# Transformer layer with NSA, gated linear and MoBA attention branches, feed-forward

A Trainium2 kernel in raw Bass, and a series of changes to it. Each change is traced through the code, then its result is given.

Weight chunks arrive by DMA into the `raw` slots and are split into high and low parts, so that `three` forms each product from three matmuls. The softmax attention runs over 96 units, each one a branch, a head and a query tile, in a software pipeline of steps. In a step TensorE scores one unit, transposes an older one and multiplies a still older one by its values; VectorE adds the bias and takes the maximum, ScalarE exponentiates, GpSimd scales, and ScalarE and VectorE alternate in copying transposes into `pT`. Score, transpose and output banks rotate, as do eight slots of `sc`. Semaphores such as `s_full`, `s_max`, `s_prob`, `t_full`, `t_out`, `pv_done` and `head_lo` count finished units or heads and order the reuse of banks and buffers.

## The inputs

The reference program's inputs, by name, type and shape:

~~~text
x: float32 [1, 512, 1024]
rel_bias: float32 [32, 16]
norm_mix_pre: float32 [1, 1024]
norm_mix_post: float32 [1, 1024]
norm_ffn_pre: float32 [1, 1024]
norm_ffn_post: float32 [1, 1024]
w_in: float32 [1, 1024, 7464]
nsa_pe_k: float32 [1, 32, 64]
nsa_pe_v: float32 [1, 32, 64]
nsa_cmp_k_w1: float32 [1, 2048, 64]
nsa_cmp_k_w2: float32 [1, 64, 64]
nsa_cmp_v_w1: float32 [1, 2048, 64]
nsa_cmp_v_w2: float32 [1, 64, 64]
gla_gate_w2: float32 [1, 16, 256]
gla_gate_b: float32 [1, 256]
gla_norm: float32 [1, 128]
w_branch_a: float32 [1, 512, 1024]
w_branch_b: float32 [1, 512, 1024]
w_branch_c: float32 [1, 512, 1024]
w_out: float32 [1, 1024, 1024]
w_ffn_in: float32 [1, 1024, 5632]
w_ffn_out: float32 [1, 2816, 1024]
~~~

## The kernel

This version passes the check below. Parts that the changes do not touch are left out, as marked.

~~~python
from contextlib import ExitStack
import numpy as np
import concourse.bass as bass
from concourse import mybir
F32 = mybir.dt.float32
F32R = mybir.dt.float32r
BF16 = mybir.dt.bfloat16
U16 = mybir.dt.uint16
U8 = mybir.dt.uint8
ALU = mybir.AluOpType
ACT = mybir.ActivationFunctionType
AX = mybir.AxisListType
P = 128
SEQ, D = 512, 1024
NT = SEQ // P
KD = D // P
HID = 2816
NF = HID // P
EPS = 1e-6
MASKED = -1e30
CHUNK = 1024
RAW_SLOTS, SPLIT_SLOTS = 4, 2
A_Q, A_KC, A_VC, A_KS, A_VS, A_KW, A_VW, A_G = 0, 512, 640, 768, 896, 1024, 1152, 1280
B_Q, B_K, B_V, B_R, B_LR = 1304, 1560, 1816, 2328, 2840
C_Q, C_K, C_V, M_G = 2856, 3368, 3880, 4392
STRAIGHT = ([("ag", 0), ("blr", 0), ("bq", 0), ("bq", 1), ("bk", 0), ("bk", 1)]
            + [("bv", j) for j in range(4)] + [("br", j) for j in range(4)]
            + [("kc", 0), ("vc", 0), ("w1k", 0), ("w1k", 1), ("w1v", 0), ("w1v", 1), ("ks", 0), ("kw", 0)]
            + [("nv", 0), ("nv", 1)] + [("aq", j) for j in range(4)]
            + [("cq", j) for j in range(4)] + [("ck", j) for j in range(4)] + [("cv", j) for j in range(4)])
C_MERGE = len(STRAIGHT)
C_OUT = C_MERGE + 8 * 6
C_FIN = C_OUT + 8
C_FOUT = C_FIN + 2 * NF
N_CHUNKS = C_FOUT + NF
WIDTH = {"ag": KD * 24, "blr": KD * 16}
FIRST_MOBA = STRAIGHT.index(("cq", 0))
CMP_BACK = FIRST_MOBA + 3
# ... lines 39 to 42 left out
SBUF_BASE = 16512
LEVELS = [64, 32, 16, 8, 4, 2, 1]
def single_bank_chunks():
    index, n = {}, 0
    for c, (kind, j) in enumerate(STRAIGHT):
        if kind in ("bv", "br", "nv", "cv"):
            continue
        if kind in ("w1k", "w1v") and j == 1:
            index[c] = n - 1
            continue
        index[c] = n
        n += 1
    return index
SINGLE = single_bank_chunks()
TM_USE = {"bv": 0, "br": 1, "ot": 2, "nv": 3, "cv": 4}
AUX = (["lrT", "z0", "z1", "bT0", "bT1"] + [f"lv{l}_{t}" for l in range(8) for t in range(NT)]
       + ["kd0", "kd1", "o0", "s0", "o1", "s1", "o2", "s2", "o3", "cmp"])
AUX_AT = {name: i for i, name in enumerate(AUX)}
NSA_UNITS = [(br, 4 * g + p, i) for p in range(4) for g in range(2) for i in range(NT) for br in ("s", "w")]
MOBA_UNITS = [("m", h, i) for h in range(8) for i in range(NT)]
UNITS = NSA_UNITS + MOBA_UNITS
N_NSA = len(NSA_UNITS)
T_LAG, PV_LAG = 4, 6
STEPS = len(UNITS) + PV_LAG + 1
def program(nc, wpack, small_d, rows_d, onehot_d, mask_d, x_d, out_d):
    ctx = ExitStack()
    with ctx:
        def sem(name):
            return ctx.enter_context(nc.semaphore(name))
        bank = [ctx.enter_context(nc.psum_tensor(f"bank{i}", [P, 512], F32)) for i in range(8)]
        def at(kib, name, shape, dt=F32):
            return nc.alloc_sbuf_tensor_at(name, shape, dt, offset=int(SBUF_BASE + kib * 1024))
        hh = at(0, "h_hi", [P, KD, SEQ], F32R)
        hl = at(16, "h_lo", [P, KD, SEQ], F32R)
        raw = at(32, "w_raw", [P, RAW_SLOTS, CHUNK])
        wh = at(48, "w_hi", [P, SPLIT_SLOTS, CHUNK], F32R)
        wl = at(56, "w_lo", [P, SPLIT_SLOTS, CHUNK], F32R)
        small = at(64, "small", [P, S_END])
        ident = at(67, "ident", [P, P])
        tri = at(67.5, "tri", [P, P])
        lmask = at(106, "lmask", [P, 8, P], U16)
        gate = at(69, "gate", [P, NT, 24])
# ... lines 85 to 89 left out
        band = at(88, "band", [P, 16, 256])
        fullb = at(104, "fullb", [P, 2, 512])
        ghid = at(104, "ghid", [64, 6, P])
        cmpb = at(108, "cmpb", [P, NT, 8, 32])
# ... lines 94 to 102 left out
        akl = at(132, "ak_lo", [P, 2, SEQ], F32R)
        av = at(136, "av", [P, NT, 256])
        kxh = at(140, "kx_hi", [P, 2, 32, 32], F32R)
        kxl = at(148, "kx_lo", [P, 2, 32, 32], F32R)
        gq = at(156, "gq", [P, 1024])
        gk = at(160, "gk", [P, 1024])
        gv = at(164, "gv", [P, NT, 512])
        gr = at(172, "gr", [P, NT, 512])
        gz = at(180, "gz", [P, 1024])
        zz = at(184, "zz", [P, 2, 1024])
        bT = at(192, "bT", [P, 1024])
        attnT = at(196, "attnT", [P, NT, 4, P])
        state = at(204, "state", [P, 2, 256])
        lr = at(206, "lr", [P, NT, 16])
        ebl = at(206.5, "ebl", [P, 8])
        pcs = at(188, "pcs", [P, NT * 8, 32])
        pcT = at(192, "pcT", [P, NT, 256])
        sc = at(164, "sc", [P, 8, 512])
        pT = at(188, "pT", [P, 2, 512])
        oah = at(112, "oa_hi", [P, 4, SEQ], F32R)
        oal = at(120, "oa_lo", [P, 4, SEQ], F32R)
        ckh = at(204, "ck_hi", [P, 32], F32R)
        ckl = at(204.125, "ck_lo", [P, 32], F32R)
        cvv = at(204.25, "cvv", [P, 2, 64])
        ast = at(204.75, "ast", [P, 8, 4])
        cst = at(205, "cst", [P, 4, 32])
        cqh = at(140, "cq_hi", [P, 4, SEQ], F32R)
        cql = at(148, "cq_lo", [P, 4, SEQ], F32R)
        kmh = at(180, "ckey_hi", [P, 4, SEQ], F32R)
        kml = at(196, "ckey_lo", [P, 4, SEQ], F32R)
        cv = at(156, "cv", [P, NT, 512])
        och = at(140, "oc_hi", [P, 4, SEQ], F32R)
        ocl = at(148, "oc_lo", [P, 4, SEQ], F32R)
        meh = at(156, "me_hi", [P, KD, SEQ], F32R)
        mel = at(172, "me_lo", [P, KD, SEQ], F32R)
        sig = at(188, "sig", [P, 2, SEQ])
        mrg = at(192, "mrg", [P, 2, SEQ])
# ... lines 140 to 175 left out
        hid_u, hid_e, hid_ready, cmp_ready = sem("hid_u"), sem("hid_e"), sem("hid_ready"), sem("cmp_ready")
        cs_full, cs_sub, cs_exp, cs_prob, cs_tr, cs_T = (sem("cs_full"), sem("cs_sub"), sem("cs_exp"),
                                                         sem("cs_prob"), sem("cs_tr"), sem("cs_T"))
        bias_ready, s_full, s_max, s_exp = sem("bias_ready"), sem("s_full"), sem("s_max"), sem("s_exp")
        s_rcp, s_prob, t_full, pv_done = sem("s_rcp"), sem("s_prob"), sem("t_full"), sem("pv_done")
        t_out = [sem("t_out_act"), sem("t_out_dve")]
        head_hi, head_lo = sem("head_hi"), sem("head_lo")
        d_sig, d_free, d_acc, d_mh, d_ml = sem("d_sig"), sem("d_free"), sem("d_acc"), sem("d_mh"), sem("d_ml")
# ... lines 184 to 191 left out
        def landed(eng, slot, turn):
            eng.wait_ge(w_in[slot], 16 * (turn + 1))
        def lo_split(eng, c):
            if c < C_MERGE:
                eng.wait_ge(w_lo_pool, c + 1)
            else:
                eng.wait_ge(w_lo_dve, c + 1 - C_MERGE)
        def single_out(eng, c):
            eng.wait_ge(s_free[SINGLE[c] % 2], SINGLE[c] // 2 + 1)
        def tile_done(eng, c, group, t):
            if t < NT - 1:
                eng.wait_ge(tm_done, 3 * group + t + 1)
            else:
                eng.wait_ge(w_used, c + 1)
        def y_tile_done(eng, t):
            if t < NT - 1:
                eng.wait_ge(y_full, t + 1)
            else:
                eng.wait_ge(w_used, C_OUT + 8)
        def aux_full(eng, name):
            eng.wait_ge(aux_done, AUX_AT[name] + 1)
        def aux_out(eng, name):
            eng.wait_ge(aux_free[AUX_AT[name] % 2], AUX_AT[name] // 2 + 1)
        def aux_bank(name):
            return bank[6 + AUX_AT[name] % 2]
        def single_bank(c):
            return bank[4 + SINGLE[c] % 2]
        def slot_of(kind, j=0):
            return STRAIGHT.index((kind, j))
        def qkv(u):
            br, h, i = UNITS[u]
            if br == "m":
                b, p = 64 * (h % 2), h // 2
                return (cqh[b:b + 64, p], cql[b:b + 64, p], kmh[b:b + 64, p], kml[b:b + 64, p],
                        cv[:, :, 64 * h:64 * h + 64])
            g, p, s = h // 4, h % 4, 0 if br == "s" else 1
            b = 64 * g
            return (aqh[b:b + 64, p], aql[b:b + 64, p], akh[b:b + 64, s], akl[b:b + 64, s],
                    av[:, :, 128 * s + 64 * g:128 * s + 64 * g + 64])
        def head_of(u):
            if u < N_NSA:
                return u // 8, u % 8 == 0, u % 8 == 7
            return 8 + (u - N_NSA) // 4, u % 4 == 0, u % 4 == 3
        def bias_head(n):
            return UNITS[8 * n][1] if n < 8 else n
        def output_bank(n):
            b = 64 * (n % 2)
            return bank[4 + n % 2][b:b + 64, :]
        def head_rows(n):
            hi_, lo_ = (oah, oal) if n < 8 else (och, ocl)
            b, p = 64 * (n % 2), n % 8 // 2
            return hi_[b:b + 64, p, :], lo_[b:b + 64, p, :]
        def level_view(ap, s):
            return ap.rearrange("p (n u s) -> p n u s", u=2, s=s)
        def transposed_hi(sa, t):
            for half in range(2):
                sa.wait_ge(n_T, 2 * t + half + 1)
                sa.activation(hh[:, 4 * half:4 * half + 4, P * t:P * t + P],
                              bank[4 * half + t][:, :].rearrange("p (k c) -> p k c", k=4),
                              ACT.Copy).then_inc(n_hi, 1)
        def attention_act(sa):
            for u in range(STEPS):
                if u < len(UNITS):
                    n = P * (UNITS[u][2] + 1)
                    sa.wait_ge(s_max, u + 1)
                    sa.activation(sc[:, u % 8, 0:n], sc[:, u % 8, 0:n], ACT.Exp, bias=ast[:, u % 8, 0:1],
                                  scale=-1.0, accum_out=ast[:, u % 8, 1:2]).then_inc(s_exp, 1)
                v = u - T_LAG
                if 0 <= v < len(UNITS) and v % 2 == 0:
                    n = P * (UNITS[v][2] + 1)
                    sa.wait_ge(t_full, v + 1)
                    if v >= 2:
                        sa.wait_ge(pv_done, v - 1)
                    sa.activation(pT[:, 0, 0:n], bank[2][:, 0:n], ACT.Copy).then_inc(t_out[0], 1)
                v = u - PV_LAG - 1
                if 0 <= v < len(UNITS) and head_of(v)[2]:
                    n = head_of(v)[0]
                    sa.wait_ge(pv_done, v + 1)
                    sa.activation(head_rows(n)[0], output_bank(n), ACT.Copy).then_inc(head_hi, 1)
        def transposed_lo(ve, t):
            for half in range(2):
                ve.wait_ge(n_hi, 2 * t + half + 1)
                ve.tensor_tensor(hl[:, 4 * half:4 * half + 4, P * t:P * t + P],
                                 bank[4 * half + t][:, :].rearrange("p (k c) -> p k c", k=4),
                                 hh[:, 4 * half:4 * half + 4, P * t:P * t + P].bitcast(F32),
                                 ALU.subtract).then_inc(n_lo, 1)
        def compressed_scores(ve, link):
            for t in range(NT):
                ve.wait_ge(cs_full, t // 2 + 1)
                ins = ve.tensor_tensor(pcs[:, 8 * t:8 * t + 8, :], bank[6 + t // 2][:, 256 * (t % 2):256 * (t % 2) + 256]
                                       .rearrange("p (h n) -> p h n", h=8), cmpb[:, t, :, :], ALU.add)
                link(ins)
# ... lines 284 to 294 left out
                                  gate[:, :, :].rearrange("p t (h b) -> p t h b", b=3)[:, :, :, 0], ALU.mult))
            ve.tensor_tensor(pcs[:, :, :], pcs[:, :, :], cst[:, 3, :].unsqueeze(2).broadcast_to([P, 32, 32]),
                             ALU.mult).then_inc(cs_prob, 1)
        def attention_dve(ve, link):
            def full_bias(n):
                h = bias_head(n)
                ve.tensor_copy(fullb[:, n % 2, 0:256], band[:, h, 0:1].broadcast_to([P, 256])).then_inc(bias_ready, 1)
                ve.tensor_copy(fullb[:, n % 2, 256:512], band[:, h, :]).then_inc(bias_ready, 1)
            full_bias(0)
            for u in range(STEPS):
                if u < len(UNITS):
                    n = P * (UNITS[u][2] + 1)
                    k, first, _ = head_of(u)
                    ve.wait_ge(s_full, u + 1)
                    if u >= 8:
                        ve.wait_ge(t_full, u - 7)
                    if first:
                        ve.wait_ge(bias_ready, 2 * k + 2)
                    ve.tensor_tensor_reduce(sc[:, u % 8, 0:n], bank[u % 2][:, 0:n], fullb[:, k % 2, 512 - n:512],
                                            -1.0, 3e38, ALU.add, ALU.min, ast[:, u % 8, 0:1]).then_inc(s_max, 1)
                    if first and k + 1 < 16:
                        if k > 0:
                            ve.wait_ge(s_max, u)
                        full_bias(k + 1)
                v = u - 1
                if 0 <= v < len(UNITS):
                    br, h, i = UNITS[v]
                    ve.wait_ge(s_exp, v + 1)
                    if br == "m":
                        ve.reciprocal(ast[:, v % 8, 2:3], ast[:, v % 8, 1:2]).then_inc(s_rcp, 1)
                    else:
                        g = 3 * h + (1 if br == "s" else 2)
                        link(ve.reciprocal(ast[:, v % 8, 3:4], ast[:, v % 8, 1:2]))
                        ve.tensor_tensor(ast[:, v % 8, 2:3], ast[:, v % 8, 3:4], gate[:, i, g:g + 1],
                                         ALU.mult).then_inc(s_rcp, 1)
                v = u - T_LAG
                if 0 <= v < len(UNITS) and v % 2 == 1:
                    n = P * (UNITS[v][2] + 1)
                    ve.wait_ge(t_full, v + 1)
                    if v >= 2:
                        ve.wait_ge(pv_done, v - 1)
                    ve.tensor_copy(pT[:, 1, 0:n], bank[3][:, 0:n]).then_inc(t_out[1], 1)
                    if v == len(UNITS) - 1:
                        ve.wait_ge(t_out[0], len(UNITS) // 2)
                        ve.engine_nop().then_inc(d_free, 2)
                v = u - PV_LAG - 1
                if 0 <= v < len(UNITS) and head_of(v)[2]:
                    n = head_of(v)[0]
                    hi_, lo_ = head_rows(n)
                    ve.wait_ge(head_hi, n + 1)
                    ve.tensor_tensor(lo_, output_bank(n), hi_.bitcast(F32), ALU.subtract).then_inc(head_lo, 1)
        def compressed_scores_pe(te, three, other_rows):
            te.wait_ge(cmp_ready, 8)
            single_out(te, slot_of("aq", 3))
            single_out(te, slot_of("aq", 2))
            for k in range(2):
                for h in range(8):
                    if h == 4:
                        other_rows(last)
                    for t in (2 * k, 2 * k + 1):
                        r = slice(64 * (h // 4), 64 * (h // 4) + 64)
                        cols = slice(t * P, t * P + P)
                        at_ = 256 * (t % 2) + 32 * h
                        last = three(bank[6 + k][:, at_:at_ + 32], aqh[r, h % 4, cols], aql[r, h % 4, cols],
                                     ckh[r, :], ckl[r, :], True, True)
                last.then_inc(cs_full, 1)
        def compressed_transposes(te):
            te.wait_ge(cs_prob, 1)
            for k in range(2):
                for t in range(2 * k, 2 * k + 2):
                    for g in range(2):
                        last = te.transpose(bank[6 + k][:, (2 * (t % 2) + g) * P:(2 * (t % 2) + g) * P + P],
                                            pcs[:, 8 * t + 4 * g:8 * t + 4 * g + 4, :].rearrange("p h n -> p (h n)"),
                                            ident[:, :])
                last.then_inc(cs_tr, 1)
        def attention_pe(te, mm, three):
            for t in range(NT):
                te.wait_ge(tm_free[t], 5)
            single_out(te, slot_of("ck", 3))
            single_out(te, slot_of("ck", 2))
            for u in range(STEPS):
                if u < len(UNITS):
                    br, h, i = UNITS[u]
                    qh, ql, kh, kl, _ = qkv(u)
                    n, cols = P * (i + 1), slice(P * i, P * i + P)
                    if u >= 2:
                        te.wait_ge(s_max, u - 1)
                    three(bank[u % 2][:, 0:n], qh[:, cols], ql[:, cols], kh[:, 0:n], kl[:, 0:n], True,
                          True).then_inc(s_full, 1)
                v = u - T_LAG
                if 0 <= v < len(UNITS):
                    te.wait_ge(s_prob, v + 1)
                    if v >= 2:
                        te.wait_ge(t_out[v % 2], v // 2)
                    for j in range(UNITS[v][2] + 1):
                        last = te.transpose(bank[2 + v % 2][:, P * j:P * j + P], sc[:, v % 8, P * j:P * j + P],
                                            ident[:, :])
                    last.then_inc(t_full, 1)
                v = u - PV_LAG
                if 0 <= v < len(UNITS):
                    br, h, i = UNITS[v]
                    values = qkv(v)[4]
                    n, first, _ = head_of(v)
                    if first and n >= 2:
                        te.wait_ge(head_lo, n - 1)
                    if v == 1:
                        te.wait_ge(cs_T, 2)
                    te.wait_ge(t_out[v % 2], v // 2 + 1)
                    out = output_bank(n)[:, P * i:P * i + P]
                    for j in range(i + 1):
                        last = mm(out, values[:, j, :], pT[:, v % 2, P * j:P * j + P], start=j == 0 and br != "w",
                                  stop=j == i and br == "m", skip_group_check=True)
                    if br == "w":
                        g, r = h // 4, 32 * (h % 4)
                        last = mm(out, cvv[r:r + 32, g, :], pcT[r:r + 32, i, g * P:g * P + P], start=False, stop=True,
                                  skip_group_check=True)
                    last.then_inc(pv_done, 1)
        @block.sync
        def _(sp):
            sp.dma_start(small[:, :], small_d[:, :]).then_inc(small_in, 16)
            for t in range(NT):
                sp.dma_start(xs[:, t, :], x_d[t * P:(t + 1) * P, :]).then_inc(x_in[t], 16)
            sp.dma_start(wpre[:, :], rows_d[0, :, :]).then_inc(wpre_in, 16)
            def fetch(c):
                if c >= RAW_SLOTS:
                    sp.wait_ge(w_hi, c - RAW_SLOTS + 1)
                    lo_split(sp, c - RAW_SLOTS)
                sp.dma_start(raw[:, c % RAW_SLOTS, :], wpack[c, :, :]).then_inc(w_in[c % RAW_SLOTS], 16)
            first = C_MERGE + 2 * RAW_SLOTS
            for c in range(first):
                fetch(c)
            sp.wait_ge(s_max, len(UNITS))
            sp.dma_start(xr[:, :, :], x_d.rearrange("(t p) d -> p t d", p=P)).then_inc(xr_in, 16)
            sp.dma_start(wpost[:, :], rows_d[1, :, :]).then_inc(posts_in, 16)
# ... lines 429 to 444 left out
        def _(pool):
# ... lines 446 to 456 left out
            def lo(c):
                s, b = c % RAW_SLOTS, c % SPLIT_SLOTS
                n = WIDTH.get(STRAIGHT[c][0], CHUNK)
                landed(pool, s, c // RAW_SLOTS)
                pool.wait_ge(w_hi, c + 1)
                pool.tensor_tensor(wl[:, b, 0:n], raw[:, s, 0:n], wh[:, b, 0:n].bitcast(F32),
                                   ALU.subtract).then_inc(w_lo_pool, 1)
            def scale(u):
                n = P * (UNITS[u][2] + 1)
                pool.wait_ge(s_rcp, u + 1)
                pool.wait_ge(s_exp, u + 1)
                pool.tensor_tensor(sc[:, u % 8, 0:n], sc[:, u % 8, 0:n],
                                   ast[:, u % 8, 2:3].broadcast_to([P, n]), ALU.mult).then_inc(s_prob, 1)
            lo(0)
            lo(1)
            for c in range(C_MERGE):
# ... lines 473 to 475 left out
                if 0 <= k < NT:
                    pool.wait_ge(o_ms, k + 1)
                    pool.tensor_tensor(stat[:, 32 + 4 * k:36 + 4 * k], stat[:, 16 + 4 * k:20 + 4 * k],
                                       minus_half[:, 0:4], ALU.pow).then_inc(o_rstd, 1)
            for u in range(len(UNITS)):
                scale(u)
            for t in range(NT):
# ... lines 483 to 493 left out
        def _(sa):
            sa.dma_start(onehot[:, :].bitcast(U16), onehot_d[:, :]).then_inc(onehot_in, 16)
            sa.dma_start(lmask[:, :, :], mask_d[:, :, :]).then_inc(mask_in, 16)
            def hi(c):
                s, b = c % RAW_SLOTS, c % SPLIT_SLOTS
                n = WIDTH.get(STRAIGHT[c][0], CHUNK) if c < C_MERGE else CHUNK
                landed(sa, s, c // RAW_SLOTS)
                if c >= SPLIT_SLOTS:
                    sa.wait_ge(w_used, c - SPLIT_SLOTS + 1)
                sa.activation(wh[:, b, 0:n], raw[:, s, 0:n], ACT.Copy).then_inc(w_hi, 1)
            sa.wait_ge(small_in, 16)
            for i in range(10):
                sa.wait_ge(table_full, i + 1)
                ps = bank[i % 8]
                if i < 2:
                    for k in range(2):
                        ins = sa.activation(cmpb[:, 2 * i + k].rearrange("p h n -> p n h"),
                                            ps[:, 256 * k:256 * k + 256].rearrange("p (n h) -> p n h", h=8),
                                            ACT.Copy)
                else:
                    ins = sa.activation(band[:, :, 32 * (i - 2):32 * (i - 1)].rearrange("p h c -> p c h"),
                                        ps[:, :].rearrange("p (c h) -> p c h", h=16), ACT.Copy)
                ins.then_inc(table_out, 1)
                if i in (4, 6):
# ... lines 518 to 524 left out
            for k in range(KD):
                sa.wait_ge(xT_full, k + 1)
                sa.activation(hh[:, k, :], bank[k][:, :], ACT.Copy).then_inc(h_hi, 1)
            def prep_exp(l):
                sa.wait_ge(e_ready, 2 * l + 2)
                sa.activation(zz[:, l % 2, :], zz[:, l % 2, :], ACT.Exp).then_inc(ex_ready, 1)
            for c in range(C_MERGE):
# ... lines 532 to 540 left out
                elif kind == "bq":
                    sa.activation(gq[:, 512 * j:512 * j + 512], ps[:, :], ACT.Copy, scale=0.125).then_inc(done, 1)
                elif kind == "bk":
                    sa.activation(gk[:, 512 * j:512 * j + 512], ps[:, :], ACT.Copy).then_inc(done, 1)
                elif kind in ("kc", "vc"):
                    kv = 0 if kind == "kc" else 1
                    sa.activation(kxh[:, kv, 0:16, 0:31],
                                  ps[:, 0:496].rearrange("p (n l) -> p l n", l=16), ACT.Copy).then_inc(s_hi, 1)
                    sa.activation(kxh[:, kv, 16:32, 0:31],
                                  ps[:, 16:512].rearrange("p (n l) -> p l n", l=16), ACT.Copy).then_inc(s_hi, 1)
                    sa.activation(kxh[:, kv, :, 31], small[:, (S_PEK, S_PEV)[kv]:(S_PEK, S_PEV)[kv] + 32],
                                  ACT.Copy).then_inc(pe_col, 1)
                elif kind in ("ks", "kw"):
                    sa.activation(akh[:, 0 if kind == "ks" else 1, :], ps[:, :], ACT.Copy).then_inc(s_hi, 1)
                elif kind in ("aq", "cq"):
                    sa.activation((aqh if kind == "aq" else cqh)[:, j, :], ps[:, :], ACT.Copy,
                                  scale=0.125).then_inc(s_hi, 1)
                elif kind == "ck":
                    sa.activation(kmh[:, j, :], ps[:, :], ACT.Copy).then_inc(s_hi, 1)
                elif kind == "bv" and j == 3:
                    for t in range(NT):
                        tile_done(sa, c, 0, t)
                        sa.activation(gv[:, t, :], bank[t][:, :], ACT.Copy).then_inc(tm_free[t], 1)
                elif kind == "br" and j == 3:
                    for t in range(NT):
                        tile_done(sa, c, 1, t)
                        sa.activation(gr[:, t, :], bank[t][:, :], ACT.Exp, scale=-1.0).then_inc(tm_exp, 1)
                elif kind == "nv" and j == 1:
                    for t in range(NT):
                        tile_done(sa, c, 2, t)
                        sa.activation(av[:, t, :], bank[t][:, 0:256], ACT.Copy).then_inc(tm_free[t], 1)
                elif kind == "cv" and j == 3:
                    for t in range(NT):
                        tile_done(sa, c, 3, t)
                        sa.activation(cv[:, t, :], bank[t][:, :], ACT.Copy).then_inc(tm_free[t], 1)
                if c == 3:
                    aux_out(sa, "z0")
# ... lines 578 to 583 left out
                if c == 5:
                    for p in range(2):
                        aux_full(sa, f"bT{p}")
                        sa.activation(bT[:, 512 * p:512 * p + 512], aux_bank(f"bT{p}")[:, :],
                                      ACT.Copy).then_inc(aux_free[AUX_AT[f"bT{p}"] % 2], 1)
                if 6 <= c < 13:
                    prep_exp(c - 6)
# ... lines 591 to 597 left out
                if c == 15:
                    for k in range(2):
                        aux_full(sa, f"kd{k}")
                        sa.activation(gz[:, 512 * k:512 * k + 512], aux_bank(f"kd{k}")[:, :],
                                      ACT.Copy).then_inc(aux_free[AUX_AT[f"kd{k}"] % 2], 1)
                if 16 <= c < 20:
                    t = c - 16
# ... lines 605 to 608 left out
                if c == 20:
                    for t in range(NT):
                        sa.wait_ge(ot_full, t + 1)
                        sa.activation(obh[:, :, P * t:P * t + P], bank[t][:, :].rearrange("p (h c) -> p h c", h=4),
                                      ACT.Copy, scale=small[:, S_GNORM:S_GNORM + 1]).then_inc(ot_hi, 1)
                    sa.wait_ge(hid_u, 1)
                    sa.activation(ghid[:, 3, :], ghid[:, 2, :], ACT.Exp, scale=-1.0).then_inc(hid_e, 1)
# ... lines 616 to 618 left out
                if c == CMP_BACK:
                    for k in range(2):
                        sa.wait_ge(cs_tr, k + 1)
                        sa.activation(pcT[:, 2 * k:2 * k + 2, :].rearrange("p a b -> p (a b)"), bank[6 + k][:, :],
                                      ACT.Copy).then_inc(cs_T, 1)
            attention_act(sa)
            with sa.Fori(0, 4) as i:
                for s in range(6):
                    for part in range(2):
# ... lines 628 to 634 left out
                        sa.wait_ge(w_used, i * 12 + c - SPLIT_SLOTS + 1)
                        sa.activation(wh[:, c % 2, 0:n], raw[:, c % RAW_SLOTS, 0:n], ACT.Copy).then_inc(w_hi, 1)
                    if s % 3 == 2:
                        sa.wait_ge(d_acc, i * 4 + 2 * (s // 3) + 2)
                        sa.activation(meh[:, bass.ds(i * 2 + s // 3, 1), :].rearrange("p o n -> p (o n)"),
                                      mrg[:, s // 3, :], ACT.Copy).then_inc(d_mh, 1)
            for m in range(7):
                hi(C_OUT + m + 2)
# ... lines 643 to 657 left out
            with sa.Fori(0, NF // 2) as i:
                for f in range(2):
                    for part in range(2):
# ... lines 661 to 666 left out
                        sa.wait_ge(w_used, i * 4 + c - SPLIT_SLOTS + 1)
                        sa.activation(wh[:, c % 2, :], raw[:, c % RAW_SLOTS, :], ACT.Copy).then_inc(w_hi, 1)
            def act_hi(k):
                sa.wait_ge(f_free, k + 3)
                if k >= 2:
                    sa.wait_ge(w_used, C_FOUT + k - 1)
                sa.activation(ash[:, k % 2, :], act[:, k, :], ACT.Copy).then_inc(a_hi, 1)
            for k in range(4):
                act_hi(k)
                if k >= 2:
                    hi(C_FOUT + k)
            with sa.Fori(0, 4) as i:
                for k in range(4, 8):
                    c = C_FOUT + k
                    sa.wait_ge(w_used, i * 4 + c - 1)
                    sa.activation(ash[:, k % 2, :], act[:, bass.ds(i * 4 + k, 1), :].rearrange("p o n -> p (o n)"),
                                  ACT.Copy).then_inc(a_hi, 1)
                    sa.wait_ge(w_in[c % RAW_SLOTS], i * 16 + 16 * (c // RAW_SLOTS + 1))
                    sa.activation(wh[:, c % 2, :], raw[:, c % RAW_SLOTS, :], ACT.Copy).then_inc(w_hi, 1)
            for k in range(20, NF):
                act_hi(k)
# ... lines 688 to 696 left out
        def _(ve):
            chain = [0]
            def link(ins):
                chain[0] += 1
                ins.then_inc(dchain, 1)
                ve.wait_ge(dchain, chain[0])
# ... lines 703 to 727 left out
            def lo(c):
                b = c % SPLIT_SLOTS
                ve.wait_ge(w_hi, c + 1)
                ve.tensor_tensor(wl[:, b, :], raw[:, c % RAW_SLOTS, :], wh[:, b, :].bitcast(F32),
                                 ALU.subtract).then_inc(w_lo_dve, 1)
# ... lines 733 to 745 left out
            def gla_mul(l):
                s = LEVELS[l]
                z = level_view(zz[:, l % 2, :], s)
                ve.wait_ge(ex_ready, l + 1)
                if l == 0:
                    single_out(ve, slot_of("bq", 1))
                    single_out(ve, slot_of("bk", 0))
                    single_out(ve, slot_of("bk", 1))
                ve.tensor_tensor(z[:, :, 0, :], z[:, :, 0, :], level_view(gk[:, :], s)[:, :, 0, :],
                                 ALU.mult).then_inc(z_ready, 1)
                ve.tensor_tensor(z[:, :, 1, :], z[:, :, 1, :], level_view(gq[:, :], s)[:, :, 1, :],
                                 ALU.mult).then_inc(z_ready, 1)
            def gla_pick(l):
                for t in range(NT):
                    aux_full(ve, f"lv{l}_{t}")
                    if l == 0 and t == 0:
                        ve.wait_ge(mask_in, 16)
                        ve.wait_ge(const_ready, 3)
                    if l > 0:
                        aux_out(ve, f"lv{l - 1}_{t}")
                    ve.copy_predicated(attnT[:, t, :, :], lmask[:, l:l + 1, :].broadcast_to([P, 4, P]),
                                       aux_bank(f"lv{l}_{t}")[:, :].rearrange("p (h c) -> p h c", h=4)
                                       ).then_inc(aux_free[AUX_AT[f"lv{l}_{t}"] % 2], 1)
            def silu_r(t):
                ve.wait_ge(tm_exp, t + 1)
                link(ve.tensor_scalar(gr[:, t, :], gr[:, t, :], 1.0, None, ALU.add))
                link(ve.reciprocal(gr[:, t, :], gr[:, t, :]))
                ve.tensor_tensor(gr[:, t, :], gr[:, t, :], bank[t][:, :], ALU.mult).then_inc(tm_free[t], 1)
            for c in range(C_MERGE):
# ... lines 775 to 785 left out
                elif kind in ("kc", "vc"):
# ... lines 787 to 795 left out
                    ve.tensor_tensor(kxl[:, kv, 16:32, 0:31], ps[:, 16:512].rearrange("p (n l) -> p l n", l=16),
                                     kxh[:, kv, 16:32, 0:31].bitcast(F32), ALU.subtract).then_inc(done, 1)
                elif kind in ("w1k", "w1v") and j == 1:
                    kv = 0 if kind == "w1k" else 1
                    ve.wait_ge(w_used, c + 1)
# ... lines 801 to 936 left out
            def y_mean(t):
                ve.wait_ge(y_sq, 2 * t + 2)
                link(ve.tensor_tensor(stat[:, t:t + 1], stat[:, 48 + 2 * t:49 + 2 * t],
                                      stat[:, 49 + 2 * t:50 + 2 * t], ALU.add))
                ve.tensor_scalar(stat[:, 4 + t:5 + t], stat[:, t:t + 1], 1.0 / D, EPS, ALU.mult,
                                 ALU.add).then_inc(y_ms, 1)
# ... lines 943 to 980 left out
            def act_lo(k):
                ve.wait_ge(a_hi, k + 1)
                ve.tensor_tensor(asl[:, k % 2, :], act[:, k, :], ash[:, k % 2, :].bitcast(F32),
                                 ALU.subtract).then_inc(a_lo, 1)
# ... lines 985 to 1000 left out
            def z_mean(t):
                ve.wait_ge(z_sq, 2 * t + 2)
                link(ve.tensor_tensor(stat[:, t:t + 1], stat[:, 56 + 2 * t:57 + 2 * t],
                                      stat[:, 57 + 2 * t:58 + 2 * t], ALU.add))
                ve.tensor_scalar(stat[:, 36 + t:37 + t], stat[:, t:t + 1], 1.0 / D, EPS, ALU.mult,
                                 ALU.add).then_inc(z_ms, 1)
# ... lines 1007 to 1019 left out
        def _(te):
            mm = nc.tensor.matmul
            rows_done = [0]
            def other_rows(ins):
                rows_done[0] += 1
                ins.then_inc(pe_rows, 1)
                te.wait_ge(pe_rows, rows_done[0])
            def three(out, lh, ll, rh, rl, start, stop):
                mm(out, ll, rh, start=start, stop=False, skip_group_check=True)
                mm(out, lh, rl, start=False, stop=False, skip_group_check=True)
                return mm(out, lh, rh, start=False, stop=stop, skip_group_check=True)
            def feature_major(out, b, k0=0, nk=KD, xh=hh, xl=hl):
                for k in range(nk):
                    last = three(out, wh[:, b, k * P:k * P + P], wl[:, b, k * P:k * P + P], xh[:, k, :], xl[:, k, :],
                                 k == 0, k == nk - 1)
                return last
            te.wait_ge(small_in, 16)
            te.wait_ge(onehot_in, 16)
            te.wait_ge(rel_ready, 4)
            for i in range(10):
                if i >= 8:
                    te.wait_ge(table_out, i - 7)
                if i < 2:
                    for k in range(64):
                        t, n = 2 * i + k // 32, k % 32
                        d = P * t - 16 * n - 31 + D0
                        last = mm(bank[i][:, 8 * k:8 * k + 8], onehot[:, d:d + P], rel3[:, 0:8], start=True, stop=True)
                else:
                    for k in range(32):
                        d = P - (32 * (i - 2) + k) + D0
                        last = mm(bank[i % 8][:, 16 * k:16 * k + 16], onehot[:, d:d + P], rel3[:, :],
                                  start=True, stop=True)
                last.then_inc(table_full, 1)
# ... lines 1053 to 1059 left out
            def aux_free_for(name):
                n = AUX_AT[name]
                if n >= 2:
                    te.wait_ge(aux_free[n % 2], n // 2)
                else:
                    te.wait_ge(h_lo, 8)
# ... lines 1066 to 1133 left out
            for c in range(C_MERGE):
# ... lines 1135 to 1208 left out
                if c == 21:
# ... lines 1210 to 1213 left out
                    mm(ps[0:64, 64:128], ghid[:, 5, 64:128], small[0:64, S_CV2:S_CV2 + 64], start=True,
                       stop=True).then_inc(aux_done, 1)
                if c == FIRST_MOBA - 1:
                    compressed_scores_pe(te, three, other_rows)
# ... lines 1218 to 1270 left out
            def down(k, t, start, stop):
                b = k % 2
                for half in range(2):
                    cols = slice(512 * half, 512 * half + 512)
                    last = three(bank[4 * half + t][:, :], ash[:, b, t * P:t * P + P], asl[:, b, t * P:t * P + P],
                                 wh[:, b, cols], wl[:, b, cols], start, stop)
                return last
# ... lines 1278 to 1308 left out
            for t in range(NT):
                down(NF - 2, t, False, False)
                down(NF - 1, t, False, True).then_inc(z_full, 1)
def bucket_of(distance):
    n = np.maximum(distance, 1).astype(np.float32)
    large = 16 + (np.log(n / np.float32(16)) / np.float32(np.log(8.0)) * 16).astype(np.int32)
    return np.where(distance < 16, distance, np.minimum(large, 31))
def distance_onehot():
    d = np.arange(D_TABLE) - D0
    table = np.zeros((97, D_TABLE), np.uint16)
    for k in range(3):
        cols = np.nonzero(d >= 0)[0]
        table[32 * k + bucket_of(d[cols]), cols] = 0x3F80
    table[96, d < 0] = 0x3F80
    return table
def level_masks():
    j, i = np.arange(P)[:, None], np.arange(P)[None, :]
    masks = [(i // (2 * s) == j // (2 * s)) & (j // s % 2 == 0) & (i // s % 2 == 1) for s in LEVELS] + [i == j]
    return np.ascontiguousarray(np.stack(masks, 1).astype(np.uint16))
# ... lines 1328 to 1330 left out
    def tiles(m):
        k, n = m.shape
        return m.reshape(k // P, P, n).transpose(1, 0, 2).reshape(P, k // P * n)
# ... lines 1334 to 1382 left out
def kernel(**inputs):
# ... lines 1384 to 1392 left out
    args = [nc.dram_tensor(n, v.shape, mybir.dt.from_np(v.dtype), kind="ExternalInput").ap()
            for n, v in arrays.items()]
    args.append(nc.dram_tensor("x_out", (1, SEQ, D), F32, kind="ExternalOutput").ap())
# ... lines 1396 to 1398 left out
~~~

## The check

Each version is built for the chip and then run in the instruction-level simulator with its race detector on. The run must end, and the outputs must be finite and agree with the reference within bounds. A version can fail by a data race (a PSUM bank conflict among them), a semaphore race, a deadlock, NaN or inf, wrong values, a read of memory that it has not written, or a refusal by the build. The simulator fills memory that was never written with NaN and refuses most reads of bytes that still belong to an earlier tile.

## Change 1, to the kernel above

~~~diff
--- before.py
+++ after.py
@@ -58,12 +58,13 @@
 AUX = (["lrT", "z0", "z1", "bT0", "bT1"] + [f"lv{l}_{t}" for l in range(8) for t in range(NT)]
        + ["kd0", "kd1", "o0", "s0", "o1", "s1", "o2", "s2", "o3", "cmp"])
 AUX_AT = {name: i for i, name in enumerate(AUX)}
-NSA_UNITS = [(br, 4 * g + p, i) for p in range(4) for g in range(2) for i in range(NT) for br in ("s", "w")]
-MOBA_UNITS = [("m", h, i) for h in range(8) for i in range(NT)]
+TILE_ORDER = (3, 0, 2, 1)
+NSA_UNITS = [(br, 4 * g + p, i) for p in range(4) for g in range(2) for i in TILE_ORDER for br in ("s", "w")]
+MOBA_UNITS = [("m", h, i) for h in range(8) for i in TILE_ORDER]
 UNITS = NSA_UNITS + MOBA_UNITS
 N_NSA = len(NSA_UNITS)
-T_LAG, PV_LAG = 4, 6
-STEPS = len(UNITS) + PV_LAG + 1
+T_LAG, PV_LAG = 5, 7
+STEPS = len(UNITS) + PV_LAG + 2
 def program(nc, wpack, small_d, rows_d, onehot_d, mask_d, x_d, out_d):
     ctx = ExitStack()
     with ctx:
@@ -118,7 +119,7 @@
         pcs = at(188, "pcs", [P, NT * 8, 32])
         pcT = at(192, "pcT", [P, NT, 256])
         sc = at(164, "sc", [P, 8, 512])
-        pT = at(188, "pT", [P, 2, 512])
+        pT = [at(188, "pT0", [P, 512]), at(190, "pT1", [P, 512]), at(70, "pT2", [P, 512])]
         oah = at(112, "oa_hi", [P, 4, SEQ], F32R)
         oal = at(120, "oa_lo", [P, 4, SEQ], F32R)
         ckh = at(204, "ck_hi", [P, 32], F32R)
@@ -232,6 +233,8 @@
             if u < N_NSA:
                 return u // 8, u % 8 == 0, u % 8 == 7
             return 8 + (u - N_NSA) // 4, u % 4 == 0, u % 4 == 3
+        def score_bank(u):
+            return bank[(0, 1, 6, 7)[u % 4]]
         def bias_head(n):
             return UNITS[8 * n][1] if n < 8 else n
         def output_bank(n):
@@ -260,9 +263,9 @@
                 if 0 <= v < len(UNITS) and v % 2 == 0:
                     n = P * (UNITS[v][2] + 1)
                     sa.wait_ge(t_full, v + 1)
-                    if v >= 2:
-                        sa.wait_ge(pv_done, v - 1)
-                    sa.activation(pT[:, 0, 0:n], bank[2][:, 0:n], ACT.Copy).then_inc(t_out[0], 1)
+                    if v >= 3:
+                        sa.wait_ge(pv_done, v - 2)
+                    sa.activation(pT[v % 3][:, 0:n], bank[2][:, 0:n], ACT.Copy).then_inc(t_out[0], 1)
                 v = u - PV_LAG - 1
                 if 0 <= v < len(UNITS) and head_of(v)[2]:
                     n = head_of(v)[0]
@@ -331,13 +334,13 @@
                 if 0 <= v < len(UNITS) and v % 2 == 1:
                     n = P * (UNITS[v][2] + 1)
                     ve.wait_ge(t_full, v + 1)
-                    if v >= 2:
-                        ve.wait_ge(pv_done, v - 1)
-                    ve.tensor_copy(pT[:, 1, 0:n], bank[3][:, 0:n]).then_inc(t_out[1], 1)
+                    if v >= 3:
+                        ve.wait_ge(pv_done, v - 2)
+                    ve.tensor_copy(pT[v % 3][:, 0:n], bank[3][:, 0:n]).then_inc(t_out[1], 1)
                     if v == len(UNITS) - 1:
                         ve.wait_ge(t_out[0], len(UNITS) // 2)
                         ve.engine_nop().then_inc(d_free, 2)
-                v = u - PV_LAG - 1
+                v = u - PV_LAG - 2
                 if 0 <= v < len(UNITS) and head_of(v)[2]:
                     n = head_of(v)[0]
                     hi_, lo_ = head_rows(n)
@@ -377,9 +380,11 @@
                     br, h, i = UNITS[u]
                     qh, ql, kh, kl, _ = qkv(u)
                     n, cols = P * (i + 1), slice(P * i, P * i + P)
-                    if u >= 2:
-                        te.wait_ge(s_max, u - 1)
-                    three(bank[u % 2][:, 0:n], qh[:, cols], ql[:, cols], kh[:, 0:n], kl[:, 0:n], True,
+                    if u == 2:
+                        te.wait_ge(cs_T, 2)
+                    if u >= 4:
+                        te.wait_ge(s_max, u - 3)
+                    three(score_bank(u)[:, 0:n], qh[:, cols], ql[:, cols], kh[:, 0:n], kl[:, 0:n], True,
                           True).then_inc(s_full, 1)
                 v = u - T_LAG
                 if 0 <= v < len(UNITS):
@@ -397,12 +402,10 @@
                     n, first, _ = head_of(v)
                     if first and n >= 2:
                         te.wait_ge(head_lo, n - 1)
-                    if v == 1:
-                        te.wait_ge(cs_T, 2)
                     te.wait_ge(t_out[v % 2], v // 2 + 1)
                     out = output_bank(n)[:, P * i:P * i + P]
                     for j in range(i + 1):
-                        last = mm(out, values[:, j, :], pT[:, v % 2, P * j:P * j + P], start=j == 0 and br != "w",
+                        last = mm(out, values[:, j, :], pT[v % 3][:, P * j:P * j + P], start=j == 0 and br != "w",
                                   stop=j == i and br == "m", skip_group_check=True)
                     if br == "w":
                         g, r = h // 4, 32 * (h % 4)
~~~

The change reorders query tiles by `TILE_ORDER`, lengthens both lags, makes `pT` three buffers, has `attention_pe` write scores to four banks through `score_bank`, and delays the `lo_` subtraction one step. Two things are to be checked: whether the bytes `pT2` takes at offset 70 hold nothing still needed, and whether `tensor_tensor_reduce` reads each unit's scores from the bank `three` wrote.

`at(70, "pT2", [P, 512])` takes 2 KiB, offsets 70 to 72. The printed `gate` at 69 holds 384 bytes, and `band` starts at 88. The first write to `pT2` is unit 2's copy, which `attention_act` reaches in step 7 because `T_LAG` is 5. What decides happens before that step.

`attention_pe` writes units 0, 1, 2, 3 and 4 to banks 0, 1, 6, 7 and 0. `attention_dve` still reads `bank[u % 2][:, 0:n]`, so unit 2 is read from bank 0, columns 0 to 127, after `ve.wait_ge(s_full, u + 1)` sees 3. Unit 4, three key tiles plus none beyond 384 columns, is written to bank 0 once `te.wait_ge(s_max, u - 3)` sees 1, which covers only VectorE's unit 0. Transposes start in step 5, so no other wait stands between.

VectorE's unit 2 read and TensorE's unit 4 write are therefore unordered on one bank and all four quadrants, which the Trainium skill's PSUM page calls a collision. Unit 2 also reduces scores that are not its own, but wrong values show only when outputs are compared, after this race.

Verdict: it fails with a data race.

Result: the version failed with a data race.

~~~text
PsumBankConflict: PSUM bank conflict (core 0): DVE READ(bank0) and the earlier PE WRITE(bank0) both use PSUM bank 0, partitions 0-31, and nothing orders them: the earlier instruction is PE instruction #2179 and engine DVE is only synchronized with PE instructions through #2173. Two engines may not access one 2048-byte PSUM bank within the same 32-partition quadrant at the same time, reads included and whether or not their bytes overlap (here partitions 0-127 on PE and 0-127 on DVE): the bank is one single-ported RAM per partition and the hardware does not arbitrate. On trn2 the NEFF runs to completion and NRT reports TRAINIUM_NC_ERROR_TYPE_PSUM_COLLISION (NRT_EXEC_COMPLETED_WITH_ERR, code 1004), a colliding read can return corrupted data and a colliding Activation or DVE write is mostly dropped; measured for every pairing of a PE write, an Activation read or write and a DVE read or write in one block, clean across quadrants and across banks. Order the two with a semaphore wait, or put them on different banks. (neuron-cc's scheduler fences such pairs, in a pass concourse does not run; Tile serializes the accesses to each PSUM bank.)
[cut]
~~~

## Change 2, to the kernel above

This one passes the check and is taken as given; a later change starts from it.

~~~diff
--- before.py
+++ after.py
@@ -58,12 +58,13 @@
 AUX = (["lrT", "z0", "z1", "bT0", "bT1"] + [f"lv{l}_{t}" for l in range(8) for t in range(NT)]
        + ["kd0", "kd1", "o0", "s0", "o1", "s1", "o2", "s2", "o3", "cmp"])
 AUX_AT = {name: i for i, name in enumerate(AUX)}
-NSA_UNITS = [(br, 4 * g + p, i) for p in range(4) for g in range(2) for i in range(NT) for br in ("s", "w")]
-MOBA_UNITS = [("m", h, i) for h in range(8) for i in range(NT)]
+TILE_ORDER = (3, 0, 2, 1)
+NSA_UNITS = [(br, 4 * g + p, i) for p in range(4) for g in range(2) for i in TILE_ORDER for br in ("s", "w")]
+MOBA_UNITS = [("m", h, i) for h in range(8) for i in TILE_ORDER]
 UNITS = NSA_UNITS + MOBA_UNITS
 N_NSA = len(NSA_UNITS)
-T_LAG, PV_LAG = 4, 6
-STEPS = len(UNITS) + PV_LAG + 1
+T_LAG, PV_LAG = 5, 7
+STEPS = len(UNITS) + PV_LAG + 2
 def program(nc, wpack, small_d, rows_d, onehot_d, mask_d, x_d, out_d):
     ctx = ExitStack()
     with ctx:
@@ -118,7 +119,7 @@
         pcs = at(188, "pcs", [P, NT * 8, 32])
         pcT = at(192, "pcT", [P, NT, 256])
         sc = at(164, "sc", [P, 8, 512])
-        pT = at(188, "pT", [P, 2, 512])
+        pT = [at(188, "pT0", [P, 512]), at(190, "pT1", [P, 512]), at(70, "pT2", [P, 512])]
         oah = at(112, "oa_hi", [P, 4, SEQ], F32R)
         oal = at(120, "oa_lo", [P, 4, SEQ], F32R)
         ckh = at(204, "ck_hi", [P, 32], F32R)
@@ -232,6 +233,8 @@
             if u < N_NSA:
                 return u // 8, u % 8 == 0, u % 8 == 7
             return 8 + (u - N_NSA) // 4, u % 4 == 0, u % 4 == 3
+        def score_bank(u):
+            return bank[(0, 1, 6, 7)[u % 4]]
         def bias_head(n):
             return UNITS[8 * n][1] if n < 8 else n
         def output_bank(n):
@@ -260,9 +263,9 @@
                 if 0 <= v < len(UNITS) and v % 2 == 0:
                     n = P * (UNITS[v][2] + 1)
                     sa.wait_ge(t_full, v + 1)
-                    if v >= 2:
-                        sa.wait_ge(pv_done, v - 1)
-                    sa.activation(pT[:, 0, 0:n], bank[2][:, 0:n], ACT.Copy).then_inc(t_out[0], 1)
+                    if v >= 3:
+                        sa.wait_ge(pv_done, v - 2)
+                    sa.activation(pT[v % 3][:, 0:n], bank[2][:, 0:n], ACT.Copy).then_inc(t_out[0], 1)
                 v = u - PV_LAG - 1
                 if 0 <= v < len(UNITS) and head_of(v)[2]:
                     n = head_of(v)[0]
@@ -310,7 +313,7 @@
                         ve.wait_ge(t_full, u - 7)
                     if first:
                         ve.wait_ge(bias_ready, 2 * k + 2)
-                    ve.tensor_tensor_reduce(sc[:, u % 8, 0:n], bank[u % 2][:, 0:n], fullb[:, k % 2, 512 - n:512],
+                    ve.tensor_tensor_reduce(sc[:, u % 8, 0:n], score_bank(u)[:, 0:n], fullb[:, k % 2, 512 - n:512],
                                             -1.0, 3e38, ALU.add, ALU.min, ast[:, u % 8, 0:1]).then_inc(s_max, 1)
                     if first and k + 1 < 16:
                         if k > 0:
@@ -331,9 +334,9 @@
                 if 0 <= v < len(UNITS) and v % 2 == 1:
                     n = P * (UNITS[v][2] + 1)
                     ve.wait_ge(t_full, v + 1)
-                    if v >= 2:
-                        ve.wait_ge(pv_done, v - 1)
-                    ve.tensor_copy(pT[:, 1, 0:n], bank[3][:, 0:n]).then_inc(t_out[1], 1)
+                    if v >= 3:
+                        ve.wait_ge(pv_done, v - 2)
+                    ve.tensor_copy(pT[v % 3][:, 0:n], bank[3][:, 0:n]).then_inc(t_out[1], 1)
                     if v == len(UNITS) - 1:
                         ve.wait_ge(t_out[0], len(UNITS) // 2)
                         ve.engine_nop().then_inc(d_free, 2)
@@ -377,9 +380,11 @@
                     br, h, i = UNITS[u]
                     qh, ql, kh, kl, _ = qkv(u)
                     n, cols = P * (i + 1), slice(P * i, P * i + P)
-                    if u >= 2:
-                        te.wait_ge(s_max, u - 1)
-                    three(bank[u % 2][:, 0:n], qh[:, cols], ql[:, cols], kh[:, 0:n], kl[:, 0:n], True,
+                    if u == 2:
+                        te.wait_ge(cs_T, 2)
+                    if u >= 4:
+                        te.wait_ge(s_max, u - 3)
+                    three(score_bank(u)[:, 0:n], qh[:, cols], ql[:, cols], kh[:, 0:n], kl[:, 0:n], True,
                           True).then_inc(s_full, 1)
                 v = u - T_LAG
                 if 0 <= v < len(UNITS):
@@ -397,12 +402,10 @@
                     n, first, _ = head_of(v)
                     if first and n >= 2:
                         te.wait_ge(head_lo, n - 1)
-                    if v == 1:
-                        te.wait_ge(cs_T, 2)
                     te.wait_ge(t_out[v % 2], v // 2 + 1)
                     out = output_bank(n)[:, P * i:P * i + P]
                     for j in range(i + 1):
-                        last = mm(out, values[:, j, :], pT[:, v % 2, P * j:P * j + P], start=j == 0 and br != "w",
+                        last = mm(out, values[:, j, :], pT[v % 3][:, P * j:P * j + P], start=j == 0 and br != "w",
                                   stop=j == i and br == "m", skip_group_check=True)
                     if br == "w":
                         g, r = h // 4, 32 * (h % 4)
~~~

## Change 3, on top of change 2

~~~diff
--- before.py
+++ after.py
@@ -340,7 +340,7 @@
                     if v == len(UNITS) - 1:
                         ve.wait_ge(t_out[0], len(UNITS) // 2)
                         ve.engine_nop().then_inc(d_free, 2)
-                v = u - PV_LAG - 1
+                v = u - PV_LAG - 2
                 if 0 <= v < len(UNITS) and head_of(v)[2]:
                     n = head_of(v)[0]
                     hi_, lo_ = head_rows(n)
~~~

The change moves the subtraction that writes `lo_` and increments `head_lo` in `attention_dve` one step later, from `u - PV_LAG - 1` to `u - PV_LAG - 2`. Two things are to be checked: whether `STEPS` still reaches the last head's subtraction, and whether `attention_pe`'s `head_lo` wait can always be met without the engines waiting on each other in a cycle.

`STEPS = len(UNITS) + PV_LAG + 2` is 96 + 7 + 2 = 105, so u ends at 104. There `v = u - PV_LAG - 2` is 95, the last unit of head 15. Each head's last unit v meets its subtraction in step v + 9, never above 104, so `head_lo` still reaches 16. ScalarE's half stays in step v + 8, at most 103.

`te.wait_ge(head_lo, n - 1)` stands before a head's first value product, unit v, in TensorE's step v + 7. It needs head n - 2. For n up to 8 that head ends at unit v - 9, subtracted in VectorE's step v; from n = 9 it ends at v - 5, subtracted in step v + 4.

Through step v + 4 VectorE needs `s_full` of unit v + 4 and `t_full` of unit v - 1, both from TensorE's step v + 4, and `pv_done` of unit v - 4 from step v + 3. `head_hi` comes from ScalarE's step v + 3, which needs nothing past TensorE's step v + 3. All of these precede step v + 7, so no circle closes, and the wait still holds the shared output bank until it has been read.

Verdict: it passes the check.

Result: the version passed the check.

## Change 4, to the kernel above

~~~diff
--- before.py
+++ after.py
@@ -58,12 +58,13 @@
 AUX = (["lrT", "z0", "z1", "bT0", "bT1"] + [f"lv{l}_{t}" for l in range(8) for t in range(NT)]
        + ["kd0", "kd1", "o0", "s0", "o1", "s1", "o2", "s2", "o3", "cmp"])
 AUX_AT = {name: i for i, name in enumerate(AUX)}
-NSA_UNITS = [(br, 4 * g + p, i) for p in range(4) for g in range(2) for i in range(NT) for br in ("s", "w")]
-MOBA_UNITS = [("m", h, i) for h in range(8) for i in range(NT)]
+TILE_ORDER = (3, 0, 2, 1)
+NSA_UNITS = [(br, 4 * g + p, i) for p in range(4) for g in range(2) for i in TILE_ORDER for br in ("s", "w")]
+MOBA_UNITS = [("m", h, i) for h in range(8) for i in TILE_ORDER]
 UNITS = NSA_UNITS + MOBA_UNITS
 N_NSA = len(NSA_UNITS)
-T_LAG, PV_LAG = 4, 6
-STEPS = len(UNITS) + PV_LAG + 1
+T_LAG, PV_LAG = 5, 7
+STEPS = len(UNITS) + PV_LAG + 2
 def program(nc, wpack, small_d, rows_d, onehot_d, mask_d, x_d, out_d):
     ctx = ExitStack()
     with ctx:
~~~

The change visits query tiles in `TILE_ORDER`, raises `T_LAG` and `PV_LAG` by one each, and adds one further step to `STEPS`, leaving buffers, banks and waits as printed. Two things are to be checked: whether the waits on `pv_done`, `t_out`, `s_max` and `t_full` can all be met at the new lags, and whether accumulation in `output_bank` is independent of tile order.

In step u `attention_pe` now scores unit u, transposes u - 5 and multiplies u - 7. Scores wait for `s_max` of unit u - 2. Transposes need `s_prob` of u - 5, whose reciprocal is in VectorE's step u - 4, and `t_out` of u - 7, copied in step u - 2. VectorE's `ve.wait_ge(t_full, u - 7)` names unit u - 8, transposed in TensorE's step u - 3. Copying unit u - 5 into `pT` waits for `pv_done` of u - 7, from TensorE's step u. The tightest `head_lo` wait, before unit v in step v + 7, needs unit v - 5, subtracted in step v + 3. TensorE's step u waits on nothing past the other engines' step u - 2 and no wait needs a later step, so no circle closes, and `STEPS` is 105 while unit 95 is subtracted in step 103.

In `output_bank(n)` tile i owns columns `P * i:P * i + P`. `start=j == 0 and br != "w"` clears written bits across the bank, in the quadrants written, but not data, as the Trainium skill's PSUM page states. `br` is innermost in `NSA_UNITS`, so a tile's "s" and "w" products are adjacent, and the next clear follows a finished tile. A MoBA tile is one unit. `head_of` counts units, so its last unit follows all four tiles in any order.

Verdict: it passes the check.

Result: the version passed the check.
